# A change to a kernel

A Trainium2 kernel in raw Bass. Each change is traced through the code before it is run; then its result is given, and at the end why.

## The inputs

From the reference program:

~~~python
D_MODEL = 1024
BATCH = 1
SEQ = 512
DEPTH = 1
N_MIXERS = 2
EPS = 1e-6
POOL_WINDOWS = (2, 4, 8, 16)
POOL_GROUPS = 4
POOL_GC = D_MODEL // POOL_GROUPS
MLSTM_HEADS = 8
MLSTM_DV = D_MODEL // MLSTM_HEADS
MLSTM_DQK = MLSTM_DV // 2
QK_W = MLSTM_HEADS * MLSTM_DQK
V_W = MLSTM_HEADS * MLSTM_DV
IN_W = 2 * QK_W + 2 * V_W + 2 * MLSTM_HEADS
CONV_K = 4
CHUNK = 64
N_GROUPS = 4
EXPERTS_PER_GROUP = 4
N_EXPERTS = N_GROUPS * EXPERTS_PER_GROUP
TOP_K = 2
D_FF_EXPERT = D_MODEL // 2
N_POOL = (DEPTH + N_MIXERS - 1) // N_MIXERS
N_MLSTM = DEPTH // N_MIXERS
kernel_name = "hybrid_pool_mlstm_hmoe"
_drawn_inputs = setup_inputs
def setup_inputs(seed: int = 0) -> dict:
    key = jax.random.key(seed)
    ks = jax.random.split(key, 20)
    D = D_MODEL
    f32 = jnp.float32
    nrm = lambda k, shape, s: jax.random.normal(k, shape, f32) * s
    b_f = (jnp.tile(jnp.linspace(3.0, 6.0, MLSTM_HEADS, dtype=f32)[None], (N_MLSTM, 1))
           + nrm(ks[8], (N_MLSTM, MLSTM_HEADS), 0.1))
    return {
        "x": nrm(ks[0], (BATCH, SEQ, D), 1.0),
        "mix_norm": 1.0 + nrm(ks[1], (DEPTH, D), 0.02),
        "pool_w": nrm(ks[2], (N_POOL, POOL_GROUPS, POOL_GC, POOL_GC), POOL_GC ** -0.5),
        "pool_scale": 1.0 + nrm(ks[3], (N_POOL, D), 0.02),
        "w_in": nrm(ks[4], (N_MLSTM, D, IN_W), D ** -0.5),
        "conv_w": nrm(ks[5], (N_MLSTM, CONV_K, 2 * QK_W), CONV_K ** -0.5),
        "conv_b": nrm(ks[6], (N_MLSTM, 2 * QK_W), 0.01),
        "gate_bias_i": nrm(ks[7], (N_MLSTM, MLSTM_HEADS), 0.01),
        "gate_bias_f": b_f,
        "head_norm": 1.0 + nrm(ks[9], (N_MLSTM, V_W), 0.02),
        "w_out": nrm(ks[10], (N_MLSTM, V_W, D), V_W ** -0.5),
        "ffn_norm": 1.0 + nrm(ks[11], (DEPTH, D), 0.02),
        "w_group_router": nrm(ks[12], (DEPTH, D, N_GROUPS), D ** -0.5),
        "b_group_router": nrm(ks[13], (DEPTH, N_GROUPS), 0.01),
        "w_expert_router": nrm(ks[14], (DEPTH, D, N_EXPERTS), D ** -0.5),
        "b_expert_router": nrm(ks[15], (DEPTH, N_EXPERTS), 0.01),
        "w_gate": nrm(ks[16], (DEPTH, N_EXPERTS, D, D_FF_EXPERT), D ** -0.5),
        "w_up": nrm(ks[17], (DEPTH, N_EXPERTS, D, D_FF_EXPERT), D ** -0.5),
        "w_down": nrm(ks[18], (DEPTH, N_EXPERTS, D_FF_EXPERT, D), D_FF_EXPERT ** -0.5),
        "final_norm": 1.0 + nrm(ks[19], (D,), 0.02),
    }
def setup_inputs(seed=0):
    import zlib
    import numpy as np
    out = dict(_drawn_inputs(seed))
    spreads = {}
    factors = {'b_group_router': 7.232,
     'b_expert_router': 19.464,
     'final_norm': 8.014,
     'pool_scale': 3.102,
     'ffn_norm': 3.166}
    for name, (base, spread) in spreads.items():
        noise = np.random.default_rng([zlib.crc32(name.encode()), seed]).standard_normal(out[name].shape)
        drawn = base * np.exp(spread * noise) if base else spread * noise
        out[name] = __import__('jax').numpy.asarray(drawn.astype(out[name].dtype))
    for name, factor in factors.items():
        out[name] = (out[name] * factor).astype(out[name].dtype)
    return out
~~~

## The kernel

This version passes the check below. Parts that the changes do not touch are left out, as marked.

~~~python
from contextlib import ExitStack
import numpy as np
import concourse.bass as bass
from concourse import mybir
F32 = mybir.dt.float32
F32R = mybir.dt.float32r
F16 = mybir.dt.float16
I32 = mybir.dt.int32
ALU = mybir.AluOpType
ACT = mybir.ActivationFunctionType
AX = mybir.AxisListType
P = 128
EPS = 1e-6
WINDOWS = (2, 4, 8, 16)
TOP_K = 2
FAR = 1e30
FAR_ROW = 2048
BAND_NOW, BAND_PREV, BAND_FIRST, BANDS = 0, 4, 8, 12
IDENT, BEFORE, ONES, SLOT = 0, 1, 2, 3
VEC = 4 * P
DESC, TILE_NO, PAIR, TOKEN = VEC, VEC + 16, VEC + 24, VEC + 28
CONSTS = VEC + 32
def shape_constants(E, T):
# ... lines 24 to 31 left out
    c = np.zeros((P, CONSTS), np.float32)
    for n, block in ((IDENT, s == t), (BEFORE, s < t), (ONES, s >= 0), (SLOT, t)):
        c[:, n * P:(n + 1) * P] = block
    c[:, DESC:DESC + E] = E - np.arange(E)
    c[:, TILE_NO:TILE_NO + 8] = np.arange(8)
    for i in range(T // P):
        c[:, PAIR + i] = TOP_K * (i * P + np.arange(P)) - FAR_ROW
        c[:, TOKEN + i] = i * P + np.arange(P) - FAR_ROW
    return bands.reshape(P, BANDS * P), c
def build(nc, x, x_t, router, pool_w, pool_scale, ffn_norm, w_gate, w_up, w_down, final_norm, bands, consts,
          out, G):
    T, D = x.shape
    E, _, F = w_gate.shape
    EPG = E // G
    NT, ND, NF = T // P, D // P, F // P
    GC = D // len(WINDOWS)
    CPG = GC // P
    HALF = D // 2
    NR = G + E
    W = ND * F
    CHUNKS = 4
    C = W // CHUNKS
    BUFS = 4
    STEP = 3 * CHUNKS
    OV = TOP_K * T // P - 1
    assert E % 2 == 0 and NF * D == W and HALF == 512 and F == 512 and CPG == 2 and C == 2 * F == D
    LAST_BANK = 2
    DVE_HOTS = 6
    STEP0_HOTS = 12
    assert TOP_K * T <= FAR_ROW // 2 and BUFS == CHUNKS
    rows_dram = nc.dram_tensor("normed_rows", (T, D), F32, kind="Internal").ap()
    parts = nc.dram_tensor("expert_parts", (TOP_K * T, D), F32, kind="Internal").ap()
    with ExitStack() as ctx:
        def sb(name, shape, dt=F32):
            return ctx.enter_context(nc.sbuf_tensor(name, shape, dt))
        def sem(name):
            return ctx.enter_context(nc.semaphore(name))
        bank = [ctx.enter_context(nc.psum_tensor(f"bank{i}", [P, 512], F32)) for i in range(8)]
        raw = sb("raw", [P, 2, 3, W])
# ... lines 71 to 75 left out
        x_lo = sb("x_lo", [P, ND, P], F32R)
        sil = sb("sil", [P, F])
        act = sb("act", [P, F])
        act_hi = sb("act_hi", [P, NF, P], F32R)
        act_lo = sb("act_lo", [P, NF, P], F32R)
# ... lines 81 to 88 left out
        L = sb("L", [P, NT, NR])
# ... lines 90 to 93 left out
        oh = sb("oh", [P, TOP_K, NT, E])
        mask = sb("mask", [P, NT + 1, E], F16)
        pos = sb("pos", [P, 2, NT, E])
        value = sb("value", [P, NT, E, 2], F16)
        onehot = sb("onehot", [P, E, NT, P], F16)
        slots = sb("slots", [P, E, 2], I32)
        oslots = sb("oslots", [P, 2], I32)
        wk = sb("wk", [P, TOP_K, NT])
        w_last = sb("w_last", [P, TOP_K, NT])
        weighted = sb("weighted", [P, NT, P])
        weighted_T = sb("weighted_T", [P, NT, P])
# ... lines 105 to 127 left out
        wr = small[:, 2 * ND + NR:].rearrange("p (j n) -> p j n", j=ND)
        def block_of(n):
            return cst[:, n * P:(n + 1) * P]
        ident = block_of(IDENT)
# ... lines 132 to 140 left out
        w_loaded = [[[sem(f"w{m}_loaded{s}_{a}") for a in range(2)] for m in "gud"] for s in range(2)]
# ... lines 142 to 172 left out
        gx_loaded = [sem(f"gx_loaded{s}") for s in range(2)]
        yrow_free = sem("yrow_free")
        hi_ready = sem("hi_ready")
        lo_ready = sem("lo_ready")
        used = sem("used")
        xT_psum = sem("xT_psum")
        x_hi_ready = sem("x_hi_ready")
        x_lo_ready = sem("x_lo_ready")
        sil_ready = sem("sil_ready")
        act_ready = sem("act_ready")
        actT_psum = sem("actT_psum")
        act_hi_ready = sem("act_hi_ready")
        act_lo_ready = sem("act_lo_ready")
        y_ready = sem("y_ready")
# ... lines 187 to 196 left out
        weighted_ready = sem("weighted_ready")
        weighted_psum = sem("weighted_psum")
        weighted_T_ready = sem("weighted_T_ready")
# ... lines 200 to 206 left out
        block = ctx.enter_context(nc.Block())
        def chunks_before(e):
            return e * STEP - CHUNKS
        GATE, UP, DOWN = range(3)
        def weights(e, m):
            return (w_gate, w_up, w_down)[m][e].rearrange("(j p) n -> p j n", p=P)
        def raw_at(s, m):
            return raw[:, s, m, :].rearrange("p (j n) -> p j n", j=(ND, ND, NF)[m])
        def raw_chunk(s, m, c):
            return raw[:, s, m, c * C:(c + 1) * C]
        def halves(t):
            return [t[:, 4 * b:4 * b + 4, :] for b in range(2)]
        def bank4(n):
            return bank[n][:, :].rearrange("p (j t) -> p j t", j=4)
        @block.sync
        def _(sp):
            def load_pool_w(a):
                half = slice(a * (ND // 2), (a + 1) * (ND // 2))
                sp.dma_start(wp[:, half, :], pool_w[2 * a:2 * a + 2].rearrange("g (c p) d -> p (g c) d", p=P))\
                    .then_inc(pool_w_loaded[a], 16)
            def load_xT(i):
                sp.dma_start(xT[:, i], x_t[:, i]).then_inc(xT_loaded[i], 16)
# ... lines 229 to 236 left out
            def load(e, s, m, a):
                k = (ND, ND, NF)[m] // 2
                sp.dma_start(raw_at(s, m)[:, a * k:(a + 1) * k], weights(e, m)[:, a * k:(a + 1) * k])\
                    .then_inc(w_loaded[s][m][a], 16)
            def load_both(e, s, m):
                load(e, s, m, 0)
                load(e, s, m, 1)
# ... lines 244 to 246 left out
            sp.wait_ge(band_lo_ready, 1)
            load_both(0, 0, DOWN)
            sp.wait_ge(rows_stored, 16 * NT)
            load_both(1, 1, UP)
            sp.wait_ge(gx_loaded[0], 16)
            load_both(1, 1, GATE)
            load_both(1, 1, DOWN)
            def reload(e, s, m, chunks, third_before):
                for a in range(2):
                    sp.wait_ge(lo_ready, chunks + 2 * a + 2)
                    sp.wait_ge(*third_before[a])
                    load(e, s, m, a)
            reload(2, 0, GATE, 0, ((w_loaded[1][GATE][1], 16), (w_loaded[1][DOWN][0], 16)))
            reload(2, 0, UP, CHUNKS, ((w_loaded[1][DOWN][1], 16), (w_loaded[0][GATE][0], 32)))
            def reload_step(e, s, turn, turn_before, turn_two_before):
                n = e * STEP - (2 * STEP + CHUNKS)
                same, other = w_loaded[s], w_loaded[1 - s]
                reload(e, s, GATE, n, ((other[UP][1], turn_before), (same[DOWN][0], turn_two_before)))
                reload(e, s, UP, n + CHUNKS, ((same[DOWN][1], turn_two_before), (same[GATE][0], turn)))
                reload(e - 1, 1 - s, DOWN, n + 2 * CHUNKS, ((same[GATE][1], turn), (same[UP][0], turn)))
            with sp.Fori(1, E // 2 - 1) as it:
                turns = [sp.to_reg(it * 16 + 16 * n) for n in range(3)]
                reload_step(it * 2 + 1, 1, turns[1], turns[1], turns[0])
                reload_step(it * 2 + 2, 0, turns[2], turns[1], turns[1])
            reload_step(E - 1, 1, 8 * E, 8 * E, 8 * E - 16)
            reload(E - 1, 1, DOWN, chunks_before(E - 2) + 2 * CHUNKS,
                   ((w_loaded[1][UP][1], 8 * E), (w_loaded[0][DOWN][0], 8 * E)))
            sp.wait_ge(over_ready, 1)
            n_over = sp.value_load(over[0:1, 0:1], min_val=0, max_val=T)
            with sp.If(n_over > 0):
                sp.wait_ge(o_plan, 1)
                for j in range(OV):
                    e = sp.value_load(expert_no[0:1, j:j + 1], min_val=0, max_val=E - 1)
                    if j:
                        sp.wait_ge(o_pe, 5 * j)
                    for m in range(3):
                        sp.dma_start(raw_at(0, m), weights(e, m)).then_inc(o_w_loaded, 16)
                sp.wait_ge(o_stored, 16 * OV)
            sp.nop()
            sp.wait_ge(lo_ready, chunks_before(E - 1) + 3 * CHUNKS)
            sp.dma_start(fnorm, final_norm.partition_broadcast(P)).then_inc(fnorm_loaded, 16)
            sp.wait_ge(zeros_stored, 16)
            sp.wait_ge(y_stored, 16 * (E - 1))
            for i in range(NT):
                sp.dma_start(part[:, i], parts[i * TOP_K * P:(i + 1) * TOP_K * P, :]
                             .rearrange("(p k) d -> p k d", k=TOP_K)).then_inc(part_loaded[i], 16)
            for i in range(NT):
                sp.wait_ge(out_ready, i + 1)
                sp.dma_start(out[i * P:(i + 1) * P, :], h[:, i, :]).then_inc(out_stored, 16)
            sp.wait_ge(out_stored, 16 * NT)
        @block.gpsimd
        def _(pool):
# ... lines 299 to 309 left out
            def gather(index, parity, done):
                return pool.indirect_dma_start(gx[:, parity, :], None, rows_dram, bass.IndirectOffsetOnAxis(index, 0),
                                               bounds_check=T - 1, oob_is_err=False).then_inc(done, 16)
            def scatter(index, parity, done):
                pool.indirect_dma_start(parts, bass.IndirectOffsetOnAxis(index, 0), yrow[:, parity, :], None,
                                        bounds_check=TOP_K * T - 1, oob_is_err=False).then_inc(done, 16)
            def store_results(e):
                pool.wait_ge(y_ready, 2 * e + 2)
                scatter(slots[:, e, 0:1], e % 2, y_stored)
            pool.wait_ge(slots_ready, 1)
            gather(slots[:, 0, 1:2], 0, gx_loaded[0])
            def one_hots(experts):
                for e in experts:
                    for i in range(NT):
                        ins = pool.tensor_scalar(onehot[:, e, i, :], block_of(SLOT), pos[:, 1, i, e:e + 1],
                                                 None, ALU.is_equal)
                    ins.then_inc(pool_onehot_ready, 1)
            one_hots(range(DVE_HOTS, DVE_HOTS + 1))
            pool.wait_ge(slots_ready, 2)
            gather(slots[:, 1, 1:2], 1, gx_loaded[1])
            one_hots(range(DVE_HOTS + 1, DVE_HOTS + 3))
            pool.wait_ge(xT_psum, 2)
            gather(slots[:, 2, 1:2], 0, gx_loaded[0])
            one_hots(range(DVE_HOTS + 3, E))
            for e in range(E):
                if e < E - 3:
                    pool.wait_ge(xT_psum, 2 * (e + 2))
                    gather(slots[:, e + 3, 1:2], (e + 3) % 2, gx_loaded[(e + 3) % 2])
                if e == 1:
# ... lines 339 to 361 left out
        def _(actv):
            actv.dma_start(pscale, pool_scale.partition_broadcast(P)).then_inc(pscale_loaded, 16)
            for i in range(NT):
                actv.dma_start(h[:, i, :], x[i * P:(i + 1) * P, :]).then_inc(x_loaded[i], 16)
            def load_table(turn, function):
                actv.activation(table_out[:, turn:turn + 1], table_in[:, :], function)
            actv.wait_ge(table_in_cleared, 1)
            load_table(0, ACT.Sqrt)
            actv.wait_ge(gx_cleared, 1)
            def square(n, i):
                if n + i:
                    actv.wait_ge(squared, n * NT + i)
                actv.activation(gx[:, 0, :], h[:, i, :], ACT.Square, accum_out=ss[:, n, i:i + 1]).then_inc(squared, 1)
            def square_root(turn, n, cols):
                actv.wait_ge(inv_ready, turn)
                actv.activation(root[:, n, cols], inv[:, n, cols], ACT.Sqrt).then_inc(root_ready, 1)
            def norm_z(i):
                actv.wait_ge(z_psum, i + 1)
                for b in range(2):
                    cols = slice(b * HALF, (b + 1) * HALF)
                    actv.activation(z_hi[:, i, cols], bank[2 * i + b][:, :], ACT.Copy,
                                    scale=rstd[:, 0, i:i + 1]).then_inc(z_hi_ready, 1)
            def copy_hT(i):
                for b in range(2):
                    actv.wait_ge(hT_psum, 2 * i + b + 1)
                    actv.activation(hT[:, i, 4 * b:4 * b + 4, :], bank4(4 + b), ACT.Copy).then_inc(hT_ready, 1)
            def square_h(i):
                actv.wait_ge(h_ready, i + 1)
                square(1, i)
            def square_x(i):
                actv.wait_ge(x_loaded[i], 16)
                square(0, i)
# ... lines 394 to 403 left out
            actv.activation(band_now_prev[:, :, :], band_raw[:, BAND_NOW:BAND_FIRST], ACT.Copy)
            actv.activation(band_first, band_raw[:, BAND_FIRST:BANDS], ACT.Copy).then_inc(band_hi_ready, 1)
            actv.wait_ge(rstd_ready, 2)
            norm_z(2)
            norm_z(3)
            actv.wait_ge(consts_loaded, 16)
            actv.activation(count_by[:, :, :], cst[:, BEFORE * P:(ONES + 1) * P].rearrange("p (n t) -> p n t", n=2),
                            ACT.Copy).then_inc(count_by_ready, 1)
            square_h(0)
            copy_hT(0)
# ... lines 414 to 424 left out
            actv.activation(gcol[:, 7], gcol[:, 6], ACT.Exp).then_inc(exp_ready, 1)
            load_table(1, ACT.Silu)
            actv.wait_ge(logits_done, 1)
            def round_chunks(m, s, turn, first_chunk, wait=True, chunks=range(CHUNKS)):
                for c in chunks:
                    if c % 2 == 0:
                        actv.wait_ge(w_loaded[s][m][c // 2], turn)
                    if wait:
                        actv.wait_ge(used, first_chunk + (c + 1 - BUFS))
                    actv.activation(w_hi[:, c, :], raw_chunk(s, m, c), ACT.Copy).then_inc(hi_ready, 1)
            def rows_high(e):
                for b, dst in enumerate(halves(x_hi)):
                    actv.wait_ge(xT_psum, e * 2 + (b + 1))
                    actv.activation(dst, bank4(2 + b), ACT.Copy).then_inc(x_hi_ready, 1)
            def act_high(e):
                actv.wait_ge(actT_psum, e + 1)
                actv.activation(act_hi[:, :, :], bank4(4), ACT.Copy).then_inc(act_hi_ready, 1)
            def results(e, parity, first_bank=5):
                actv.wait_ge(yrow_free, e + 1)
                for b in range(2):
                    actv.activation(yrow[:, parity, b * HALF:(b + 1) * HALF], bank[first_bank + b][:, :], ACT.Copy)\
                        .then_inc(y_ready, 1)
            def step(e, s, turn, turn_before, first=False, second=False, last=False):
                n = 0 if first else chunks_before(e)
                round_chunks(GATE, s, turn, n, wait=not first)
                if not first:
                    if not second:
                        results(e - 2, s)
                    act_high(e - 1)
                round_chunks(UP, s, turn, n + CHUNKS)
                if not first:
                    actv.wait_ge(act_ready, e)
                actv.activation(sil[:, :], bank[0][:, :], ACT.Silu).then_inc(sil_ready, 1)
                if not first:
                    round_chunks(DOWN, 1 - s, turn_before, n + 2 * CHUNKS)
                if not last:
                    rows_high(e + 1)
            rows_high(0)
            step(0, 0, 16, None, first=True)
            step(1, 1, 16, 16, second=True)
            with actv.Fori(1, E // 2 - 1) as it:
                step(it * 2, 0, it * 16 + 16, it * 16)
                step(it * 2 + 1, 1, it * 16 + 16, it * 16 + 16)
            step(E - 2, 0, 8 * E, 8 * E - 16)
            actv.wait_ge(weighted_psum, 1)
            actv.activation(weighted_T[:, :, :], bank4(7), ACT.Copy).then_inc(weighted_T_ready, 1)
            step(E - 1, 1, 8 * E, 8 * E, last=True)
            round_chunks(DOWN, 1, 8 * E, chunks_before(E), chunks=range(CHUNKS // 2))
            act_high(E - 1)
            results(E - 2, 0)
            round_chunks(DOWN, 1, 8 * E, chunks_before(E), chunks=range(CHUNKS // 2, CHUNKS))
            actv.wait_ge(used, chunks_before(E) + CHUNKS)
            results(E - 1, 1, LAST_BANK)
            actv.wait_ge(over_ready, 1)
            n_over = actv.value_load(over[0:1, 0:1], min_val=0, max_val=T)
            with actv.If(n_over > 0):
                actv.wait_ge(yrow_free, E + 1)
                with actv.Fori(0, OV) as j:
                    actv.wait_ge(o_pe, j * 5 + 3)
                    actv.activation(sil[:, :], bank[0][:, :], ACT.Silu).then_inc(o_act, 1)
                    actv.wait_ge(o_pe, j * 5 + 4)
                    actv.activation(oactT, bank4(4), ACT.Copy).then_inc(o_act, 1)
                    actv.wait_ge(o_pe, j * 5 + 5)
                    for b in range(2):
                        actv.activation(yrow[:, 0, b * HALF:(b + 1) * HALF], bank[5 + b][:, :], ACT.Copy)\
                            .then_inc(o_act, 1)
            actv.nop()
# ... lines 492 to 497 left out
        def _(v):
            steps = {"dve": 0, "o_dve_plan": 0}
            def chain(ins, own="dve"):
                done = dve if own == "dve" else o_dve_plan
                steps[own] += 1
                ins.then_inc(done, 1)
                v.wait_ge(done, steps[own])
            def rsqrt_mean(turn, n, cols):
                v.wait_ge(squared, n * NT + cols.stop)
                chain(v.tensor_scalar(ms[:, n, cols], ss[:, n, cols], 1.0 / D, EPS, ALU.mult, ALU.add))
                v.reciprocal(inv[:, n, cols], ms[:, n, cols]).then_inc(inv_ready, 1)
                v.wait_ge(root_ready, turn)
                chain(v.tensor_tensor(newton[:, n, cols], root[:, n, cols], root[:, n, cols], ALU.mult))
                chain(v.tensor_tensor(newton[:, n, cols], newton[:, n, cols], ms[:, n, cols], ALU.mult))
                chain(v.tensor_scalar(newton[:, n, cols], newton[:, n, cols], -0.5, 1.5, ALU.mult, ALU.add))
                return v.tensor_tensor(rstd[:, n, cols], newton[:, n, cols], root[:, n, cols], ALU.mult)
            def rest(dst, src, high):
                return v.tensor_tensor(dst, src, high.bitcast(F32), ALU.subtract)
            v.wait_ge(small_loaded, 16)
            v.wait_ge(pscale_loaded, 16)
            for j in range(ND):
# ... lines 519 to 521 left out
                v.scalar_tensor_tensor(wp[:, j, :], wp[:, j, :], mixn[:, j:j + 1], pscale[:, g * GC:(g + 1) * GC],
                                       ALU.mult, ALU.mult).then_inc(wp_ready, 1)
            def z_low(i):
                for b in range(2):
                    v.wait_ge(z_hi_ready, 2 * i + b + 1)
                    cols = slice(b * HALF, (b + 1) * HALF)
                    v.scalar_tensor_tensor(z_lo[:, i, cols], bank[2 * i + b][:, :], rstd[:, 0, i:i + 1],
                                           z_hi[:, i, cols].bitcast(F32), ALU.mult, ALU.subtract)\
                        .then_inc(z_lo_ready, 1)
            def add_mixed(i):
                v.wait_ge(mix_done, i + 1)
                for b in range(2):
                    cols = slice(b * HALF, (b + 1) * HALF)
                    ins = v.tensor_tensor(h[:, i, cols], bank[2 * (i % 2) + b][:, :], h[:, i, cols], ALU.add)
                ins.then_inc(h_ready, 1)
            def norm_rows(i):
                v.scalar_tensor_tensor(rows[:, i, :], h[:, i, :], rstd[:, 1, i:i + 1], ffnb, ALU.mult, ALU.mult)\
                    .then_inc(r_ready, 1)
# ... lines 540 to 548 left out
            z_low(3)
            v.tensor_tensor(wr, wr, ffnn.unsqueeze(2).to_broadcast([P, ND, NR]), ALU.mult).then_inc(wr_ready, 1)
            v.memset(mask[:, NT, :], 0.0)
            add_mixed(0)
# ... lines 553 to 567 left out
            def wide(col, n):
                return col.unsqueeze(2).to_broadcast([P, NT, n])
            def first_largest(vals, n, top, tmp, one_hot, rank):
                chain(v.tensor_tensor(tmp, vals, wide(top, n), ALU.is_equal))
                chain(v.tensor_tensor(tmp, tmp, cst[:, DESC + E - n:DESC + E].unsqueeze(1)
                                      .to_broadcast([P, NT, n]), ALU.mult))
                chain(v.tensor_reduce(rank, tmp, AX.X, ALU.max))
                chain(v.tensor_tensor(one_hot, tmp, wide(rank, n), ALU.is_equal))
# ... lines 576 to 588 left out
            first_largest(em[:, 1], E, gcol[:, 4], etmp[:, 1], oh[:, 1], gcol[:, 5])
            v.tensor_tensor(mask[:, 0:NT, :], oh[:, 0], oh[:, 1], ALU.add).then_inc(mask_ready, 1)
            v.tensor_tensor(gcol[:, 6], gcol[:, 4], gcol[:, 2], ALU.subtract).then_inc(diff_ready, 1)
            v.tensor_tensor(value[:, :, :, 0], oh[:, 1], wide(cst[:, PAIR:PAIR + NT], E), ALU.add)
            chain(v.tensor_copy(value[:, :, :, 1], wide(cst[:, TOKEN:TOKEN + NT], E)))
            v.wait_ge(pos_done, 1)
            chain(v.scalar_tensor_tensor(pos[:, 0], bank[1][:, 0:NT * E].rearrange("p (i e) -> p i e", i=NT), 1.0,
                                         mask[:, 0:NT, :], ALU.add, ALU.mult))
            chain(v.tensor_scalar(pos[:, 1], pos[:, 0], -1.0, None, ALU.add))
            def one_hots(experts):
                for e in experts:
                    for i in range(NT):
                        ins = v.tensor_scalar(onehot[:, e, i, :], block_of(SLOT), pos[:, 1, i, e:e + 1], None,
                                              ALU.is_equal)
                    ins.then_inc(onehot_ready, 1)
            one_hots(range(2))
            def slot_numbers(dst, src):
                return v.tensor_scalar(dst, src, float(FAR_ROW), None, ALU.add)
            slot_bank = bank[7][:, 0:2 * E].rearrange("p (e w) -> p e w", w=2)
            v.wait_ge(slot_psum, 1)
            slot_numbers(slots[:, 0, :], bank[6][:, 0:2]).then_inc(slots_ready, 1)
            v.tensor_copy(cnt[:, 0], bank[1][:, NT * E:NT * E + E])
            one_hots(range(2, DVE_HOTS))
            v.wait_ge(exp_ready, 2)
            chain(v.tensor_reduce(gcol[:, 8], gtmp[:, 1], AX.X, ALU.add))
            chain(v.scalar_tensor_tensor(gcol[:, 9], gcol[:, 7], 1.0, gcol[:, 8], ALU.add, ALU.mult))
            chain(v.reciprocal(wk[:, 0], gcol[:, 9]))
            chain(v.tensor_tensor(wk[:, 1], wk[:, 0], gcol[:, 7], ALU.mult))
            chain(v.tensor_reduce(cmax[:, 0:1], cnt[:, 0], AX.X, ALU.max))
            chain(v.tensor_scalar(cmax[:, 1:2], cmax[:, 0:1], -float(P), 0.0, ALU.add, ALU.max))
            v.tensor_copy(over[:, :], cmax[:, 1:2]).then_inc(over_ready, 1)
            v.wait_ge(slot_psum, DVE_HOTS)
            slot_numbers(slots[:, 1:DVE_HOTS, :], slot_bank[:, 1:DVE_HOTS, :]).then_inc(slots_ready, 1)
            def rests_of_chunks(m, s, first_chunk, chunks=range(CHUNKS)):
                for c in chunks:
                    v.wait_ge(hi_ready, first_chunk + (c + 1))
                    rest(w_lo[:, c, :], raw_chunk(s, m, c), w_hi[:, c, :]).then_inc(lo_ready, 1)
            def rows_low(e):
                for b, (dst, high) in enumerate(zip(halves(x_lo), halves(x_hi))):
                    v.wait_ge(x_hi_ready, e * 2 + (b + 1))
                    rest(dst, bank4(2 + b), high).then_inc(x_lo_ready, 1)
            def act_low(e):
                v.wait_ge(act_hi_ready, e + 1)
                rest(act_lo[:, :, :], bank4(4), act_hi[:, :, :]).then_inc(act_lo_ready, 1)
            def step(e, s, first=False, second=False, last=False):
                n = 0 if first else chunks_before(e)
                rests_of_chunks(GATE, s, n)
                if not first:
                    act_low(e - 1)
                rests_of_chunks(UP, s, n + CHUNKS)
                if not first:
                    rests_of_chunks(DOWN, 1 - s, n + 2 * CHUNKS, range(CHUNKS - 1))
                v.wait_ge(sil_ready, e + 1)
                v.wait_ge(used, n + 2 * CHUNKS)
                v.tensor_tensor(act[:, :], sil[:, :], bank[1][:, :], ALU.mult).then_inc(act_ready, 1)
                if not first:
                    rests_of_chunks(DOWN, 1 - s, n + 2 * CHUNKS, range(CHUNKS - 1, CHUNKS))
                if not last:
                    rows_low(e + 1)
                if second:
                    v.wait_ge(slot_psum, E)
                    slot_numbers(slots[:, DVE_HOTS:E, :], slot_bank[:, DVE_HOTS:E, :]).then_inc(slots_ready, 1)
            rows_low(0)
            step(0, 0, first=True)
            step(1, 1, second=True)
            with v.Fori(1, E // 2 - 1) as it:
                step(it * 2, 0)
                step(it * 2 + 1, 1)
            step(E - 2, 0)
            for k in range(TOP_K):
                ins = v.tensor_tensor(w_last[:, k], oh[:, k, :, E - 1], wk[:, k], ALU.mult)
            chain(ins)
            chain(v.tensor_tensor(w_last[:, 0], w_last[:, 0], w_last[:, 1], ALU.add))
            for i in range(NT):
                ins = v.tensor_scalar(weighted[:, i, :], onehot[:, E - 1, i, :], w_last[:, 0, i:i + 1], None, ALU.mult)
            ins.then_inc(weighted_ready, 1)
            step(E - 1, 1, last=True)
            rests_of_chunks(DOWN, 1, chunks_before(E), range(CHUNKS // 2))
            act_low(E - 1)
            rests_of_chunks(DOWN, 1, chunks_before(E), range(CHUNKS // 2, CHUNKS))
            n_over = v.value_load(over[0:1, 0:1], min_val=0, max_val=T)
            with v.If(n_over > 0):
                def plan(ins):
                    chain(ins, "o_dve_plan")
                plan(v.memset(cnt[:, 1], 0.0))
                for n in range(1, NT):
                    plan(v.scalar_tensor_tensor(cnt[:, 1], cnt[:, 0], float(n * P), cnt[:, 1], ALU.is_gt, ALU.add))
                src = 1
                for n in range(4):
                    dst = 2 + n % 2
                    d = 1 << n
                    v.tensor_copy(cnt[:, dst, 0:d], cnt[:, src, 0:d])
                    plan(v.tensor_tensor(cnt[:, dst, d:E], cnt[:, src, d:E], cnt[:, src, 0:E - d], ALU.add))
                    src = dst
                over_all = [P, OV, E]
                passed, mine = ovc[:, 0], ovc[:, 2]
                plan(v.tensor_tensor(passed, cnt[:, src].unsqueeze(1).to_broadcast(over_all),
                                      cst[:, TILE_NO:TILE_NO + OV].unsqueeze(2).to_broadcast(over_all), ALU.is_le))
                plan(v.tensor_reduce(ovf[:, 0, 0:OV], passed, AX.X, ALU.add))
                plan(v.tensor_tensor(ovc[:, 1], passed, cnt[:, 1].unsqueeze(1).to_broadcast(over_all), ALU.mult))
                plan(v.tensor_reduce(ovf[:, 1, 0:OV], ovc[:, 1], AX.X, ALU.add))
                plan(v.tensor_tensor(ovf[:, 2, 0:OV], cst[:, TILE_NO:TILE_NO + OV], ovf[:, 1, 0:OV], ALU.subtract))
                plan(v.tensor_scalar(ovf[:, 3, 0:OV], ovf[:, 2, 0:OV], 1.0, float(P), ALU.add, ALU.mult))
                v.tensor_scalar(mine[:, :, 0:1], passed[:, :, 0:1], -1.0, 1.0, ALU.mult, ALU.add)
                plan(v.tensor_tensor(mine[:, :, 1:E], passed[:, :, 0:E - 1], passed[:, :, 1:E], ALU.subtract))
                for i in range(NT):
# ... lines 695 to 704 left out
                for j in range(OV):
                    if j:
                        v.wait_ge(o_stored, 16 * j)
                    for i in range(NT):
                        ins = v.tensor_scalar(onehot[:, 0, i, :], block_of(SLOT), opos[:, 1, i, j:j + 1], None,
                                              ALU.is_equal)
                    ins.then_inc(o_dve, 1)
                    v.wait_ge(o_pe, 5 * j + 1)
                    slot_numbers(oslots[:, :], bank[7][:, 0:2]).then_inc(o_slots_ready, 1)
                    v.wait_ge(o_pe, 5 * j + 2)
                    v.tensor_copy(halves(oxT)[0], bank4(2))
                    v.tensor_copy(halves(oxT)[1], bank4(3)).then_inc(o_dve, 1)
                    v.wait_ge(o_act, 4 * j + 1)
                    v.tensor_tensor(act[:, :], sil[:, :], bank[1][:, :], ALU.mult).then_inc(o_dve, 1)
            v.nop()
            v.wait_ge(fnorm_loaded, 16)
            def add_parts(i):
                v.wait_ge(part_loaded[i], 16)
                for k in range(TOP_K):
                    chain(v.scalar_tensor_tensor(h[:, i, :], part[:, i, k, :], wk[:, k, i:i + 1], h[:, i, :],
                                                 ALU.mult, ALU.add))
                v.wait_ge(last_psum, i + 1)
                for b in range(2):
                    cols = slice(b * HALF, (b + 1) * HALF)
                    ins = v.tensor_tensor(h[:, i, cols], bank[2 * i + b][:, :], h[:, i, cols], ALU.add)
                ins.then_inc(sum_ready, 1)
            def finish(i):
                chain(rsqrt_mean(5 + i, 2, slice(i, i + 1)))
                v.scalar_tensor_tensor(h[:, i, :], h[:, i, :], rstd[:, 2, i:i + 1], fnorm,
                                       ALU.mult, ALU.mult).then_inc(out_ready, 1)
            add_parts(0)
            for i in range(1, NT):
# ... lines 737 to 740 left out
        def _(pe):
            def project(i):
                pe.wait_ge(xT_loaded[i], 16)
                for j in range(ND):
                    if i == 0:
                        pe.wait_ge(wp_ready, j + 1)
                    g, c = j // CPG, j % CPG
                    last = pe.matmul(bank[2 * i + g // 2][:, (g % 2) * GC:(g % 2 + 1) * GC],
                                     xT[:, i, j, :], wp[:, j, :], start=(c == 0), stop=(c == CPG - 1))
                last.then_inc(z_psum, 1)
# ... lines 751 to 769 left out
            def transpose_h(i):
                pe.wait_ge(h_ready, i + 1)
                if i:
                    pe.wait_ge(hT_ready, 2 * i)
                for b in range(2):
                    for j in range(4):
                        last = pe.transpose(bank[4 + b][:, j * P:(j + 1) * P],
                                            h[:, i, (4 * b + j) * P:(4 * b + j + 1) * P], ident)
                    last.then_inc(hT_psum, 1)
            def logits(i):
                pe.wait_ge(hT_ready, 2 * i + 2)
                if i == 0:
                    pe.wait_ge(z_lo_ready, 2 * NT)
                for j in range(ND):
                    last = pe.matmul(bank[6][:, i * NR:(i + 1) * NR], hT[:, i, j, :], wr[:, j, :],
                                     start=(j == 0), stop=(j == ND - 1))
                return last
# ... lines 787 to 809 left out
            def slot_sums(dst, hot, values):
                for i in range(NT):
                    last = pe.matmul(dst, hot[:, i, :], values(i), start=(i == 0), stop=(i == NT - 1))
                return last
            def slot_sums_of(e):
                slot_sums(bank[7 if e else 6][:, 2 * e:2 * e + 2], onehot[:, e], lambda i: value[:, i, e, :]).then_inc(slot_psum, 1)
            for e in range(DVE_HOTS):
                pe.wait_ge(onehot_ready, e + 1)
                slot_sums_of(e)
            def rows_transposed(parity, done):
                for b in range(2):
                    for j in range(4):
                        n = 4 * b + j
                        last = pe.transpose(bank[2 + b][:, j * P:(j + 1) * P], gx[:, parity, n * P:(n + 1) * P], ident)
                    if done:
                        last.then_inc(done, 1)
                return last
            def act_transposed():
                for j in range(NF):
                    last = pe.transpose(bank[4][:, j * P:(j + 1) * P], act[:, j * P:(j + 1) * P], ident)
                return last
            def multiply_chunk(n, c, tiles, high, low):
                pe.wait_ge(hi_ready, n + (c + 1))
                for dst, k, cols, start, _ in tiles:
                    pe.matmul(dst, high[:, k, :], w_hi[:, c, cols], start=start, stop=False)
                    pe.matmul(dst, low[:, k, :], w_hi[:, c, cols], start=False, stop=False)
                pe.wait_ge(lo_ready, n + (c + 1))
                for dst, k, cols, _, stop in tiles:
                    last = pe.matmul(dst, high[:, k, :], w_lo[:, c, cols], start=False, stop=stop)
                last.then_inc(used, 1)
            def up_or_gate(m, n):
                for c in range(CHUNKS):
                    multiply_chunk(n, c, [(bank[m][:, :], 2 * c + a, slice(a * F, (a + 1) * F),
                                           c + a == 0, (c, a) == (CHUNKS - 1, 1)) for a in range(2)], x_hi, x_lo)
            def down(n, first_bank=5):
                for c in range(CHUNKS):
                    multiply_chunk(n, c, [(bank[first_bank + b][:, :], c, slice(b * HALF, (b + 1) * HALF),
                                           c == 0, c == CHUNKS - 1) for b in range(2)], act_hi, act_lo)
            def step(e, s, loads, first=False, last=False, more_slots=()):
                n = 0 if first else chunks_before(e)
                pe.wait_ge(x_hi_ready, e * 2 + 2)
                pe.wait_ge(x_lo_ready, e * 2 + 2)
                up_or_gate(GATE, n)
                up_or_gate(UP, n + CHUNKS)
                if not last:
                    pe.wait_ge(gx_loaded[1 - s], loads)
                    rows_transposed(1 - s, xT_psum)
                for k in more_slots:
                    pe.wait_ge(pool_onehot_ready, k - DVE_HOTS + 1)
                    slot_sums_of(k)
                if not first:
                    pe.wait_ge(act_hi_ready, e)
                    pe.wait_ge(act_lo_ready, e)
                    down(n + 2 * CHUNKS)
                pe.wait_ge(act_ready, e + 1)
                act_transposed().then_inc(actT_psum, 1)
            pe.wait_ge(gx_loaded[0], 16)
            rows_transposed(0, xT_psum)
            step(0, 0, 16, first=True, more_slots=range(DVE_HOTS, STEP0_HOTS))
            step(1, 1, 32, more_slots=range(STEP0_HOTS, E))
            with pe.Fori(1, E // 2 - 1) as it:
                step(it * 2, 0, it * 16 + 16)
                step(it * 2 + 1, 1, it * 16 + 32)
            step(E - 2, 0, 8 * E)
            pe.wait_ge(weighted_ready, 1)
            for i in range(NT):
                last = pe.transpose(bank[7][:, i * P:(i + 1) * P], weighted[:, i, :], ident)
            last.then_inc(weighted_psum, 1)
            step(E - 1, 1, None, last=True)
            pe.wait_ge(act_hi_ready, E)
            pe.wait_ge(act_lo_ready, E)
            down(chunks_before(E), LAST_BANK)
            pe.wait_ge(y_ready, 2 * E)
            pe.wait_ge(over_ready, 1)
            n_over = pe.value_load(over[0:1, 0:1], min_val=0, max_val=T)
            with pe.If(n_over > 0):
                pe.wait_ge(o_plan, 1)
                for j in range(OV):
                    pe.wait_ge(o_dve, 3 * j + 1)
                    slot_sums(bank[7][:, 0:2], onehot[:, 0], lambda i: ovalue[:, i, j, :]).then_inc(o_pe, 1)
                    pe.wait_ge(o_gx_loaded, 16 * j + 16)
                    rows_transposed(0, None).then_inc(o_pe, 1)
                    pe.wait_ge(o_dve, 3 * j + 2)
                    pe.wait_ge(o_w_loaded, 48 * j + 48)
                    for m in (GATE, UP):
                        for k in range(ND):
                            last = pe.matmul(bank[m][:, :], oxT[:, k, :], raw_at(0, m)[:, k, :],
                                             start=(k == 0), stop=(k == ND - 1))
                    last.then_inc(o_pe, 1)
                    pe.wait_ge(o_dve, 3 * j + 3)
                    act_transposed().then_inc(o_pe, 1)
                    pe.wait_ge(o_act, 4 * j + 2)
                    for b in range(2):
                        for k in range(NF):
                            last = pe.matmul(bank[5 + b][:, :], oactT[:, k, :],
                                             raw_at(0, DOWN)[:, k, b * HALF:(b + 1) * HALF],
                                             start=(k == 0), stop=(k == NF - 1))
                    last.then_inc(o_pe, 1)
            pe.nop()
            pe.wait_ge(weighted_T_ready, 1)
            for i in range(NT):
                for b in range(2):
# ... lines 912 to 914 left out
def kernel(**inputs):
    import concourse.bacc as bacc
    from concourse.bass_utils import run_bass_kernel_spmd
    def of(name):
        a = np.ascontiguousarray(inputs[name])
        return a if name == "final_norm" else a.reshape(a.shape[1:])
    x = of("x")
    T, D = x.shape
    w_group, w_expert = of("w_group_router"), of("w_expert_router")
    G, E = w_group.shape[1], w_expert.shape[1]
# ... lines 925 to 939 left out
    for name, a in arrays.items():
        maps[f"in_{name}"] = a
        aps.append(nc.dram_tensor(f"in_{name}", a.shape, mybir.dt.from_np(a.dtype), kind="ExternalInput").ap())
    aps.append(nc.dram_tensor("out", x.shape, F32, kind="ExternalOutput").ap())
# ... lines 944 to 947 left out
~~~

## The check

Each version is built for the chip and then run in the instruction-level simulator with its race detector on. The run must end, and the outputs must be finite and agree with the reference within bounds. A version can fail by a data race, a semaphore race, a deadlock, NaN or inf, wrong values, a read of memory that it has not written, or a refusal by the build. The simulator fills memory that was never written with NaN and refuses most reads of bytes that still belong to an earlier tile.

## Change 1, to the kernel above

~~~diff
--- before.py
+++ after.py
@@ -55,7 +55,7 @@
     STEP = 3 * CHUNKS
     OV = TOP_K * T // P - 1
     assert E % 2 == 0 and NF * D == W and HALF == 512 and F == 512 and CPG == 2 and C == 2 * F == D
-    LAST_BANK = 2
+    SPARE_BANK = 2
     DVE_HOTS = 6
     STEP0_HOTS = 12
     assert TOP_K * T <= FAR_ROW // 2 and BUFS == CHUNKS
@@ -268,9 +268,14 @@
                 turns = [sp.to_reg(it * 16 + 16 * n) for n in range(3)]
                 reload_step(it * 2 + 1, 1, turns[1], turns[1], turns[0])
                 reload_step(it * 2 + 2, 0, turns[2], turns[1], turns[1])
-            reload_step(E - 1, 1, 8 * E, 8 * E, 8 * E - 16)
+            reload(E - 2, 0, DOWN, chunks_before(E - 3) + 2 * CHUNKS,
+                   ((w_loaded[0][UP][1], 8 * E), (w_loaded[1][DOWN][0], 8 * E - 16)))
+            reload(E - 1, 1, GATE, chunks_before(E - 3),
+                   ((w_loaded[1][DOWN][1], 8 * E - 16), (w_loaded[0][DOWN][0], 8 * E)))
+            reload(E - 1, 1, UP, chunks_before(E - 3) + CHUNKS,
+                   ((w_loaded[0][DOWN][1], 8 * E), (w_loaded[1][GATE][0], 8 * E)))
             reload(E - 1, 1, DOWN, chunks_before(E - 2) + 2 * CHUNKS,
-                   ((w_loaded[1][UP][1], 8 * E), (w_loaded[0][DOWN][0], 8 * E)))
+                   ((w_loaded[1][GATE][1], 8 * E), (w_loaded[1][UP][0], 8 * E)))
             sp.wait_ge(over_ready, 1)
             n_over = sp.value_load(over[0:1, 0:1], min_val=0, max_val=T)
             with sp.If(n_over > 0):
@@ -283,7 +288,7 @@
                         sp.dma_start(raw_at(0, m), weights(e, m)).then_inc(o_w_loaded, 16)
                 sp.wait_ge(o_stored, 16 * OV)
             sp.nop()
-            sp.wait_ge(lo_ready, chunks_before(E - 1) + 3 * CHUNKS)
+            sp.wait_ge(lo_ready, chunks_before(E - 1) + CHUNKS)
             sp.dma_start(fnorm, final_norm.partition_broadcast(P)).then_inc(fnorm_loaded, 16)
             sp.wait_ge(zeros_stored, 16)
             sp.wait_ge(y_stored, 16 * (E - 1))
@@ -444,7 +449,7 @@
                 for b in range(2):
                     actv.activation(yrow[:, parity, b * HALF:(b + 1) * HALF], bank[first_bank + b][:, :], ACT.Copy)\
                         .then_inc(y_ready, 1)
-            def step(e, s, turn, turn_before, first=False, second=False, last=False):
+            def step(e, s, turn, turn_before, first=False, second=False):
                 n = 0 if first else chunks_before(e)
                 round_chunks(GATE, s, turn, n, wait=not first)
                 if not first:
@@ -457,8 +462,9 @@
                 actv.activation(sil[:, :], bank[0][:, :], ACT.Silu).then_inc(sil_ready, 1)
                 if not first:
                     round_chunks(DOWN, 1 - s, turn_before, n + 2 * CHUNKS)
-                if not last:
-                    rows_high(e + 1)
+                rows_high(e + 1)
+            actv.wait_ge(weighted_psum, 1)
+            actv.activation(weighted_T[:, :, :], bank4(4), ACT.Copy).then_inc(weighted_T_ready, 1)
             rows_high(0)
             step(0, 0, 16, None, first=True)
             step(1, 1, 16, 16, second=True)
@@ -466,15 +472,20 @@
                 step(it * 2, 0, it * 16 + 16, it * 16)
                 step(it * 2 + 1, 1, it * 16 + 16, it * 16 + 16)
             step(E - 2, 0, 8 * E, 8 * E - 16)
-            actv.wait_ge(weighted_psum, 1)
-            actv.activation(weighted_T[:, :, :], bank4(7), ACT.Copy).then_inc(weighted_T_ready, 1)
-            step(E - 1, 1, 8 * E, 8 * E, last=True)
-            round_chunks(DOWN, 1, 8 * E, chunks_before(E), chunks=range(CHUNKS // 2))
+            n = chunks_before(E - 1)
+            round_chunks(DOWN, 0, 8 * E, n, chunks=range(CHUNKS // 2))
+            act_high(E - 2)
+            results(E - 3, 1)
+            round_chunks(DOWN, 0, 8 * E, n, chunks=range(CHUNKS // 2, CHUNKS))
+            round_chunks(GATE, 1, 8 * E, n + CHUNKS)
+            results(E - 2, 0, SPARE_BANK)
+            round_chunks(UP, 1, 8 * E, n + 2 * CHUNKS)
+            actv.wait_ge(act_ready, E - 1)
+            actv.activation(sil[:, :], bank[0][:, :], ACT.Silu).then_inc(sil_ready, 1)
+            round_chunks(DOWN, 1, 8 * E, chunks_before(E))
             act_high(E - 1)
-            results(E - 2, 0)
-            round_chunks(DOWN, 1, 8 * E, chunks_before(E), chunks=range(CHUNKS // 2, CHUNKS))
             actv.wait_ge(used, chunks_before(E) + CHUNKS)
-            results(E - 1, 1, LAST_BANK)
+            results(E - 1, 1)
             actv.wait_ge(over_ready, 1)
             n_over = actv.value_load(over[0:1, 0:1], min_val=0, max_val=T)
             with actv.If(n_over > 0):
@@ -614,6 +625,14 @@
             chain(v.scalar_tensor_tensor(gcol[:, 9], gcol[:, 7], 1.0, gcol[:, 8], ALU.add, ALU.mult))
             chain(v.reciprocal(wk[:, 0], gcol[:, 9]))
             chain(v.tensor_tensor(wk[:, 1], wk[:, 0], gcol[:, 7], ALU.mult))
+            for k in range(TOP_K):
+                ins = v.tensor_tensor(w_last[:, k], oh[:, k, :, E - 1], wk[:, k], ALU.mult)
+            chain(ins)
+            chain(v.tensor_tensor(w_last[:, 0], w_last[:, 0], w_last[:, 1], ALU.add))
+            for i in range(NT):
+                ins = v.tensor_scalar(weighted[:, i, :], block_of(SLOT), pos[:, 1, i, E - 1:E],
+                                      w_last[:, 0, i:i + 1], ALU.is_equal, ALU.mult)
+            ins.then_inc(weighted_ready, 1)
             chain(v.tensor_reduce(cmax[:, 0:1], cnt[:, 0], AX.X, ALU.max))
             chain(v.tensor_scalar(cmax[:, 1:2], cmax[:, 0:1], -float(P), 0.0, ALU.add, ALU.max))
             v.tensor_copy(over[:, :], cmax[:, 1:2]).then_inc(over_ready, 1)
@@ -630,7 +649,7 @@
             def act_low(e):
                 v.wait_ge(act_hi_ready, e + 1)
                 rest(act_lo[:, :, :], bank4(4), act_hi[:, :, :]).then_inc(act_lo_ready, 1)
-            def step(e, s, first=False, second=False, last=False):
+            def step(e, s, first=False, second=False):
                 n = 0 if first else chunks_before(e)
                 rests_of_chunks(GATE, s, n)
                 if not first:
@@ -643,8 +662,7 @@
                 v.tensor_tensor(act[:, :], sil[:, :], bank[1][:, :], ALU.mult).then_inc(act_ready, 1)
                 if not first:
                     rests_of_chunks(DOWN, 1 - s, n + 2 * CHUNKS, range(CHUNKS - 1, CHUNKS))
-                if not last:
-                    rows_low(e + 1)
+                rows_low(e + 1)
                 if second:
                     v.wait_ge(slot_psum, E)
                     slot_numbers(slots[:, DVE_HOTS:E, :], slot_bank[:, DVE_HOTS:E, :]).then_inc(slots_ready, 1)
@@ -655,17 +673,17 @@
                 step(it * 2, 0)
                 step(it * 2 + 1, 1)
             step(E - 2, 0)
-            for k in range(TOP_K):
-                ins = v.tensor_tensor(w_last[:, k], oh[:, k, :, E - 1], wk[:, k], ALU.mult)
-            chain(ins)
-            chain(v.tensor_tensor(w_last[:, 0], w_last[:, 0], w_last[:, 1], ALU.add))
-            for i in range(NT):
-                ins = v.tensor_scalar(weighted[:, i, :], onehot[:, E - 1, i, :], w_last[:, 0, i:i + 1], None, ALU.mult)
-            ins.then_inc(weighted_ready, 1)
-            step(E - 1, 1, last=True)
-            rests_of_chunks(DOWN, 1, chunks_before(E), range(CHUNKS // 2))
+            n = chunks_before(E - 1)
+            rests_of_chunks(DOWN, 0, n, range(CHUNKS // 2))
+            act_low(E - 2)
+            rests_of_chunks(DOWN, 0, n, range(CHUNKS // 2, CHUNKS))
+            rests_of_chunks(GATE, 1, n + CHUNKS)
+            rests_of_chunks(UP, 1, n + 2 * CHUNKS)
+            v.wait_ge(sil_ready, E)
+            v.wait_ge(used, n + 3 * CHUNKS)
+            v.tensor_tensor(act[:, :], sil[:, :], bank[1][:, :], ALU.mult).then_inc(act_ready, 1)
+            rests_of_chunks(DOWN, 1, chunks_before(E))
             act_low(E - 1)
-            rests_of_chunks(DOWN, 1, chunks_before(E), range(CHUNKS // 2, CHUNKS))
             n_over = v.value_load(over[0:1, 0:1], min_val=0, max_val=T)
             with v.If(n_over > 0):
                 def plan(ins):
@@ -845,15 +863,14 @@
                 for c in range(CHUNKS):
                     multiply_chunk(n, c, [(bank[first_bank + b][:, :], c, slice(b * HALF, (b + 1) * HALF),
                                            c == 0, c == CHUNKS - 1) for b in range(2)], act_hi, act_lo)
-            def step(e, s, loads, first=False, last=False, more_slots=()):
+            def step(e, s, loads, first=False, more_slots=()):
                 n = 0 if first else chunks_before(e)
                 pe.wait_ge(x_hi_ready, e * 2 + 2)
                 pe.wait_ge(x_lo_ready, e * 2 + 2)
                 up_or_gate(GATE, n)
                 up_or_gate(UP, n + CHUNKS)
-                if not last:
-                    pe.wait_ge(gx_loaded[1 - s], loads)
-                    rows_transposed(1 - s, xT_psum)
+                pe.wait_ge(gx_loaded[1 - s], loads)
+                rows_transposed(1 - s, xT_psum)
                 for k in more_slots:
                     pe.wait_ge(pool_onehot_ready, k - DVE_HOTS + 1)
                     slot_sums_of(k)
@@ -863,6 +880,10 @@
                     down(n + 2 * CHUNKS)
                 pe.wait_ge(act_ready, e + 1)
                 act_transposed().then_inc(actT_psum, 1)
+            pe.wait_ge(weighted_ready, 1)
+            for i in range(NT):
+                last = pe.transpose(bank[4][:, i * P:(i + 1) * P], weighted[:, i, :], ident)
+            last.then_inc(weighted_psum, 1)
             pe.wait_ge(gx_loaded[0], 16)
             rows_transposed(0, xT_psum)
             step(0, 0, 16, first=True, more_slots=range(DVE_HOTS, STEP0_HOTS))
@@ -871,14 +892,19 @@
                 step(it * 2, 0, it * 16 + 16)
                 step(it * 2 + 1, 1, it * 16 + 32)
             step(E - 2, 0, 8 * E)
-            pe.wait_ge(weighted_ready, 1)
-            for i in range(NT):
-                last = pe.transpose(bank[7][:, i * P:(i + 1) * P], weighted[:, i, :], ident)
-            last.then_inc(weighted_psum, 1)
-            step(E - 1, 1, None, last=True)
+            n = chunks_before(E - 1)
+            pe.wait_ge(act_hi_ready, E - 1)
+            pe.wait_ge(act_lo_ready, E - 1)
+            pe.wait_ge(x_hi_ready, 2 * E)
+            pe.wait_ge(x_lo_ready, 2 * E)
+            down(n, SPARE_BANK)
+            up_or_gate(GATE, n + CHUNKS)
+            up_or_gate(UP, n + 2 * CHUNKS)
+            pe.wait_ge(act_ready, E)
+            act_transposed().then_inc(actT_psum, 1)
             pe.wait_ge(act_hi_ready, E)
             pe.wait_ge(act_lo_ready, E)
-            down(chunks_before(E), LAST_BANK)
+            down(chunks_before(E))
             pe.wait_ge(y_ready, 2 * E)
             pe.wait_ge(over_ready, 1)
             n_over = pe.value_load(over[0:1, 0:1], min_val=0, max_val=T)
~~~

### Trace

1. The hunks, in order.
 - Constants: `LAST_BANK` becomes `SPARE_BANK`, still 2.
 - SP reloads: the tail loads DOWN of E-2 first, then GATE, UP, DOWN of E-1. Touches `raw`, `w_loaded`, `lo_ready`.
 - SP `fnorm`: the wait drops from +3*CHUNKS to +CHUNKS.
 - ACT `step`: `last` is gone. The `weighted_T` copy moves before `rows_high(0)` and reads bank 4 instead of 7.
 - ACT tail: order is DOWN(E-2), GATE, UP, DOWN(E-1), with results from 5/6, 2/3, 5/6.
 - DVE: `w_last` and `weighted` move up, from `pos` rather than `onehot`. `last` is gone and the tail is reordered.
 - PE: `last` is gone, the weighted transposes move early into bank 4, and the tail is reordered with DOWN(E-2) in banks 2/3.

2. Chunk numbers, with E=16, CHUNKS=4, STEP=12. `chunks_before(e)` is 12e-4. Step 14 uses 164..175 (GATE14, UP14, DOWN13). The new tail has n=176: DOWN14 176..179, GATE15 180..183, UP15 184..187, and DOWN15 at `chunks_before(E)`=188..191. ACT, DVE and PE all use these bases. The total is 192 on all three.

3. SP reloads: is each third of `raw` free before it is overwritten?
 - DOWN14 replaces DOWN12, rounded at 160..163; the code passes `chunks_before(13) + 8` = 160.
 - GATE15 replaces GATE13 at 152; passed 152.
 - UP15 replaces UP13 at 156; passed 156.
 - DOWN15 replaces DOWN13 at 172; passed 164+8.
 - Each half waits `chunks + 2 * a + 2`, which covers its two chunks. `lo_ready` chunk k follows `hi_ready` chunk k, so both readers are done.

4. Do the load-count waits name loads already issued? The loop ends at it=6, whose last call is `reload_step(14,...)`, loading GATE14, UP14 and DOWN13. Then `w_loaded[0][UP][1]` reaches 8*16=128 and `w_loaded[1][DOWN]` reaches 7*16=112. DOWN14 waits for 128 and 112. GATE15 waits for DOWN13's 112 and DOWN14's 128. UP15 waits for DOWN14's and GATE15's 128; DOWN15 waits for GATE15's and UP15's 128. Every value is issued before its wait and none can be made up by a later load.

5. The `fnorm` wait is now `lo_ready` ≥ 180. Old 188 meant GATE15, UP15 and DOWN14 were consumed; new 180 means DOWN14 only, so all of `raw` slot 0 is dead but GATE15 and UP15 in slot 1 may be live. Where do `fnorm` and `part` sit? Their definitions are left out. As a size check, `part` holds NT*TOP_K*D = 8192 words, two thirds of slot 0, and `fnorm` 1024 words, so both would fit in slot 0 beside each other. The old limit matches the last slot-0 reader exactly. No printed line puts them in slot 1; this stays a residual doubt.

6. Early `weighted`. `wk` is chained before it; `oh` and `pos[:, 1]` come earlier, `pos` chained. `w_last` is chained twice before its read as a scalar, which matters because the Trainium skill's Vector page says the DRAIN does not make a same-engine read-after-write safe. The new operation uses `pos[:, 1, i, E - 1:E]` and `w_last[:, 0, i:i + 1]`, two F32 pointer scalars of one dtype, with `is_equal` then `mult`. It is the same formula as the one-hot times the weight. `weighted` is its own tensor and the first write precedes `weighted_ready`.

7. Can the early waits form a cycle? PE waits `weighted_ready` after its six `slot_sums_of`. DVE, before that increment, waits `slot_psum` 1 and `exp_ready` 2. ACT issues the Exp before `load_table(1, ACT.Silu)`, and only later waits `weighted_psum`. PE's slot sums need `onehot_ready` 1..6, all raised by DVE before the weighted block. The order is Exp, DVE, PE, ACT, with no return edge.

8. Bank 4 at that time. The visible earlier contents are z of i=2 and the h transposes. `logits(i)` makes PE wait `hT_ready` 2i+2, so the last copy out of bank 4 is complete, and `z_lo_ready` 2*NT covers DVE's reads. Some PE lines between are left out. The next writer is `act_transposed` in step 0: it waits `act_ready` 1, which DVE raises after `sil_ready` 1, which ACT raises after the `weighted_T` copy. ACT is strict FIFO, so the read closes first. Bank 7 keeps the slot sums undisturbed.

9. DOWN14 into banks 2/3: does it overwrite the transposed rows of expert 15? `rows_high(15)` and `rows_low(15)` now run unconditionally at the end of step 14 and raise `x_hi_ready` and `x_lo_ready` to 32. PE waits both at `2 * E` before `down(n, SPARE_BANK)`. PE's step 14 waits `gx_loaded[1]` at 128, eight gathers of odd experts. Both readers are finished.

10. ACT's `results(E - 3, 1)` from banks 5/6 follows rounding waits of only `used` ≥ 173 and 174, while DOWN13 ends at 176. Is the read early? `act_high(E - 2)` stands between and waits `actT_psum` 15. That comes from transposes issued after DOWN13's matmuls, and the Trainium skill's TensorE page says MATMULs complete in program order. So DOWN13 has landed. DOWN15 rewrites 5/6 after `hi_ready` 189, beyond this read on ACT.

11. ACT's `results(E - 2, 0, SPARE_BANK)`: the last GATE15 rounding waited `used` ≥ 180+4-4 = 180, exactly the end of DOWN14. `yrow_free` 15 and parity 0 match the old use. Next writers of banks 2/3 come after PE's `y_ready` 32. `results(E - 1, 1)` follows `used` 192 and puts parity 1 in `yrow`, as before.

12. Silu and act for 15. UP15's last rounding waits `used` 184, so bank 0 is complete. `act_ready` 15 frees `sil`. DVE waits `sil_ready` 16 and `used` 176+12=188, so bank 1 is complete. PE's old transposes of `act` ended before `actT_psum` 15, which precedes `act_hi_ready` 15, waited in `act_low(14)`. Banks 0 and 1 are rewritten by GATE15 and UP15 only after PE passed `act_ready` 15.

13. `act_hi` and bank 4. `act_high(15)` waits `actT_psum` 16, issued after DOWN14 on PE and after `act_ready` 16, which follows DVE's `act_low(14)`. PE overwrites bank 4 after `act_hi_ready` 15 and `act_lo_ready` 15. All readers precede.

14. Deadlock in the tail: ACT rounds DOWN15 on `used` 185..188, all supplied by UP15. Then it waits `actT_psum` 16. PE waits `act_ready` 16, which DVE gives before rounding DOWN15. DVE then needs `hi_ready` 189..192, already produced, and finally `act_hi_ready` 16. PE's final down runs. For DOWN14: PE's `act_hi_ready` 15 needs ACT at `used` 174 and `actT_psum` 15, both before that wait on PE. No cycle.

15. Name checks: `n` as a Python integer is captured by no printed helper. `LAST_BANK` has no remaining printed use. The final accumulation lines are left out and unchanged; `weighted_T` still holds its values, since nothing printed rewrites it, and where `n_over` is 0, so that the `If` arms are not taken, `y_ready` 32 plus `act_lo_ready` 16 clear every bank reader.

16. Weighing: no printed line yields a fault. The riskiest new access is DOWN14 into banks 2/3, closed by `pe.wait_ge(x_lo_ready, 2 * E)` with its high twin, and by `used` 180 on the reading side. The remaining risk is the unseen placement of `fnorm` and `part` against the shortened wait, which would show as a race. The forecast is a pass.

Verdict before the run: it passes the check (chance of passing: 87 in 100).

### Result

The version passed the check.

## Why change 1 passed

A near version failed with a data race:

~~~text
PsumBankConflict: PSUM bank conflict (core 0): Activation READ(bank5) and the earlier PE WRITE(bank5) both use PSUM bank 5, partitions 0-31, and nothing orders them: the earlier instruction is PE instruction #1468 and engine Activation is only synchronized with PE instructions through #1457.
Prior Instruction I-2785 :  PE Matmult wait:S[lo_ready]>=176 out=[dt.float32@bank5_set:[[512, 128], [1, 512]]] in=[dt.float32r@w_lo_set+3072:[[4096, 128], [1, 512]], dt.float32r@act_hi_set+384:[[512, 128], [1, 128]]] start_tensor_calc=False stop_tensor_calc=True tile_size=(128, 128) tile_position=(0, 0) 
[cut]
~~~

From that version to this one:

~~~diff
--- before.py
+++ after.py
@@ -56,5 +56,5 @@
     OV = TOP_K * T // P - 1
     assert E % 2 == 0 and NF * D == W and HALF == 512 and F == 512 and CPG == 2 and C == 2 * F == D
-    LAST_BANK = 2
+    SPARE_BANK = 2
     DVE_HOTS = 6
     STEP0_HOTS = 12
@@ -475,9 +475,9 @@
             n = chunks_before(E - 1)
             round_chunks(DOWN, 0, 8 * E, n, chunks=range(CHUNKS // 2))
+            act_high(E - 2)
             results(E - 3, 1)
-            act_high(E - 2)
             round_chunks(DOWN, 0, 8 * E, n, chunks=range(CHUNKS // 2, CHUNKS))
             round_chunks(GATE, 1, 8 * E, n + CHUNKS)
-            results(E - 2, 0)
+            results(E - 2, 0, SPARE_BANK)
             round_chunks(UP, 1, 8 * E, n + 2 * CHUNKS)
             actv.wait_ge(act_ready, E - 1)
@@ -486,5 +486,5 @@
             act_high(E - 1)
             actv.wait_ge(used, chunks_before(E) + CHUNKS)
-            results(E - 1, 1, LAST_BANK)
+            results(E - 1, 1)
             actv.wait_ge(over_ready, 1)
             n_over = actv.value_load(over[0:1, 0:1], min_val=0, max_val=T)
@@ -896,7 +896,7 @@
             pe.wait_ge(act_hi_ready, E - 1)
             pe.wait_ge(act_lo_ready, E - 1)
-            down(n)
             pe.wait_ge(x_hi_ready, 2 * E)
             pe.wait_ge(x_lo_ready, 2 * E)
+            down(n, SPARE_BANK)
             up_or_gate(GATE, n + CHUNKS)
             up_or_gate(UP, n + 2 * CHUNKS)
@@ -905,5 +905,5 @@
             pe.wait_ge(act_hi_ready, E)
             pe.wait_ge(act_lo_ready, E)
-            down(chunks_before(E), LAST_BANK)
+            down(chunks_before(E))
             pe.wait_ge(y_ready, 2 * E)
             pe.wait_ge(over_ready, 1)
~~~

The riskiest place is ACT's `results(E - 3, 1)`, which reads banks 5 and 6. With E = 16, DOWN13 is chunks 172 to 175 and is complete only at `used` 176. The two roundings before the read wait only for `used` 173 and 174. `act_high(E - 2)` supplies the missing order: it waits `actT_psum` 15, raised by transposes that PE issues after DOWN13. The Trainium skill's TensorE page says that MATMULs complete in program order.

The near version put `results(E - 3, 1)` first. Its message names a PE write to bank 5 with `lo_ready` >= 176, `act_hi_set+384` and `w_lo_set+3072`: chunk 3 of DOWN13. Activation was synchronized through #1457. #1457 ends chunk 1 (`used` 174). Six matmuls of chunk 2, then four on `w_hi` and one on `w_lo` of chunk 3, give #1468. The Activation line is cut, but the only read of bank 5 that ACT issues with `used` 174 as its latest wait on PE is `results(E - 3, 1)`.

The swap alone would let DOWN14 start in banks 5/6 once `act_hi_ready` and `act_lo_ready` reach 15, with nothing to hold it behind ACT's read (not run). `down(n, SPARE_BANK)` moves it to 2/3, behind `pe.wait_ge(x_hi_ready, 2 * E)` and its low twin. `results(E - 2, 0, SPARE_BANK)` reads after `used` 180. The deciding rule, from the message, is that two engines' accesses to one bank and quadrant must be ordered. The PSUM page agrees.

On a chip. No chip run of this version is shown, and a pass in the simulator leaves that open.

The trace in hindsight. The forecast was right. Step 10 decided it: waits for `used` 173 and 174 are short of 176, and `actT_psum` 15 closes the gap. Steps 9 and 11 closed the spare banks for DOWN14. Step 5 left the placement of `fnorm` and `part` open because their definitions are left out; the pass settles that no race is reported with the limit lowered from 188 to 180. Steps 7, 8, 11 and 15 rested partly on left-out lines.

To carry over. When the tail of a software pipeline is reordered, recount for each PSUM read the highest completion count its engine has waited for against the last matmul of that accumulation. If a read moves behind the signal that releases the next accumulation, check that this accumulation uses other banks whose readers are finished.
